# A change to a kernel

A Trainium2 kernel in raw Bass. Each change is traced through the code before it is run; then its result is given, and at the end why.

## The inputs

From the reference program:

~~~python
D_MODEL = 1024
BATCH = 1
SEQ = 512
DEPTH = 2
GRID_W = 64
CTX_LEN = 256
BRANCH_W = D_MODEL // 2
N_BRANCH = 3
M_HEADS = 4
M_DV = BRANCH_W // M_HEADS
M_DQK = M_DV // 2
M_CHUNK = 128
M_INIT = -1e30
POOL_GROUPS = 4
POOL_GC = BRANCH_W // POOL_GROUPS
POOL_WINDOWS = (2, 4, 8, 16)
NA_HEADS = 8
NA_DH = BRANCH_W // NA_HEADS
NA_KH = 8
NA_KW = 16
N_EXPERTS = 16
EXPERT_FF = D_MODEL
EC_FACTOR = 2
ROPE_BASE = 10000.0
RMS_EPS = 1e-6
N_MOD = 6
SPLIT_SIZES = (M_HEADS * M_DQK, M_HEADS * M_DQK, M_HEADS * M_DV, M_HEADS * M_DV, 4 * M_HEADS,
               POOL_GROUPS * POOL_GC, NA_HEADS * NA_DH, NA_HEADS * NA_DH, NA_HEADS * NA_DH,
               N_BRANCH * D_MODEL)
PROJ_W = sum(SPLIT_SIZES)
kernel_name = 'hybrid_mlstm_pool_natten_ecmoe_dit'
_drawn_inputs = setup_inputs
def setup_inputs(seed: int = 0) -> dict:
    key = jax.random.key(seed)
    ks = jax.random.split(key, 20)
    f32 = jnp.float32
    def nrm(k, shape, scale):
        return jax.random.normal(k, shape, f32) * scale
    D = D_MODEL
    lin = jnp.linspace(3.0, 6.0, M_HEADS, dtype=f32)
    gb_base = jnp.zeros((4, M_HEADS), f32).at[1].set(lin).at[3].set(lin)
    return {
        'x': nrm(ks[0], (BATCH, SEQ, D), 1.0),
        'c': nrm(ks[1], (BATCH, D), 1.0),
        'ctx': nrm(ks[2], (BATCH, CTX_LEN, D), 1.0),
        'c_ctx': nrm(ks[3], (D,), 1.0),
        'norm_gain': 1.0 + nrm(ks[4], (DEPTH, 4, D), 0.05),
        'ada_w': nrm(ks[5], (DEPTH, D, N_MOD * D), 0.5 * D ** -0.5),
        'ada_b': nrm(ks[6], (DEPTH, N_MOD * D), 0.02),
        'w_in': nrm(ks[7], (DEPTH, D, PROJ_W), D ** -0.5),
        'mlstm_gate_bias': gb_base[None] + nrm(ks[8], (DEPTH, 4, M_HEADS), 0.1),
        'pool_w': nrm(ks[9], (DEPTH, POOL_GROUPS, POOL_GC, POOL_GC), POOL_GC ** -0.5),
        'pool_scale': 1.0 + nrm(ks[10], (DEPTH, BRANCH_W), 0.1),
        'na_rpb': nrm(ks[11], (DEPTH, NA_HEADS, 2 * NA_KH - 1, 2 * NA_KW - 1), 0.1),
        'w_branch': nrm(ks[12], (DEPTH, N_BRANCH, BRANCH_W, D), BRANCH_W ** -0.5),
        'w_out': nrm(ks[13], (DEPTH, D, D), D ** -0.5),
        'router_w': nrm(ks[14], (DEPTH, D, N_EXPERTS), D ** -0.5),
        'w_gate': nrm(ks[15], (DEPTH, N_EXPERTS, D, EXPERT_FF), D ** -0.5),
        'w_up': nrm(ks[16], (DEPTH, N_EXPERTS, D, EXPERT_FF), D ** -0.5),
        'w_down': nrm(ks[17], (DEPTH, N_EXPERTS, EXPERT_FF, D), EXPERT_FF ** -0.5),
    }
def setup_inputs(seed=0):
    import zlib
    import numpy as np
    out = dict(_drawn_inputs(seed))
    spreads = {}
    factors = {'na_rpb': 3.789}
    for name, (base, spread) in spreads.items():
        noise = np.random.default_rng([zlib.crc32(name.encode()), seed]).standard_normal(out[name].shape)
        drawn = base * np.exp(spread * noise) if base else spread * noise
        out[name] = __import__('jax').numpy.asarray(drawn.astype(out[name].dtype))
    for name, factor in factors.items():
        out[name] = (out[name] * factor).astype(out[name].dtype)
    return out
~~~

## The kernel

This version passes the check below. Parts that the changes do not touch are left out, as marked.

~~~python
import concourse.bass as bass
from concourse import mybir
from contextlib import ExitStack
F32 = mybir.dt.float32
F32R = mybir.dt.float32r
U32 = mybir.dt.uint32
ALU = mybir.AluOpType
ACT = mybir.ActivationFunctionType
AX = mybir.AxisListType
D, S, CTX, DEPTH = 1024, 512, 256, 2
TOK = S + CTX
P = 128
KD = D // P
LT, CT = S // P, CTX // P
NT = LT + CT
# ... lines 16 to 23 left out
NE, FF = 16, 1024
# ... lines 25 to 30 left out
CI, CU, CL, CMF, CMB, CNM, CED, CCOS, CSIN, CSEL = 0, 128, 256, 384, 512, 640, 768, 832, 1088, 1344
# ... lines 32 to 64 left out
def build(nc, A, out):
    ctx = ExitStack()
    with ctx:
# ... lines 68 to 70 left out
        def sem(name):
            if name not in made:
                made[name] = ctx.enter_context(nc.semaphore(name))
            return made[name]
# ... lines 75 to 78 left out
        x_raw = sb("x_sb", NT * D)[:, :]
        x_sb = x_raw.rearrange("p (t d) -> p t d", t=NT)
# ... lines 81 to 84 left out
        zone = sb("zone", ZW)
# ... lines 86 to 119 left out
        ident = cst[:, CI:CI + P]
# ... lines 121 to 139 left out
        held = [x_raw[:, 4096:5120], x_raw[:, 5120:6144], cst[:, 128:1152], small[:, at[0]:at[0] + 1024]]
# ... lines 141 to 207 left out
        grow = cut(zone, 26900, "p (s d) -> p s d", 2048, s=2)
# ... lines 209 to 214 left out
        xn = cut(zone, 12288, "p (t d) -> p t d", 6144, t=NT)
# ... lines 216 to 229 left out
        aexp = cut(zone, 25900, "p (t e) -> p t e", NT * NE, t=NT)
        asum, arec = cut(zone, 26000, None, NT), cut(zone, 26010, None, NT)
        xe = cut(zone, 18432, None, 1024)
        gained_last = [x_raw[:, 4096:5120], x_raw[:, 5120:6144], zone[:, 16384:17408], zone[:, 17408:18432]]
# ... lines 234 to 239 stand in the diff
        xeT = cut(zone, 19456, "p (k c) -> p k c", 768, k=KD)
        gsil = cut(zone, 20224, None, 768)
        hidm = cut(zone, 20992, None, 768)
        hidL = cut(zone, 21760, "p (b g m) -> p b g m", 512, b=4, g=2)
        hidC = cut(zone, 22272, "p (b g m) -> p b g m", 256, b=2, g=4)
        ytm = cut(zone, 22528, None, 768)
# ... lines 246 to 252 stand in the diff
        rooms = [cut(area, o, "p (e k c) -> p e k c", 1024 * n, e=2 * n, k=KD) for area, o, n in ROOMS]
        pidx = cut(zone, 26700, None, 8).bitcast(U32)
        PAIRS_AT = {0: (0, None), 1: (1, 2), 2: (3, 4), 3: (5, 6), 4: (7, None)}
        def pair_ps(p):
# ... lines 257 to 260 left out
        def bank(j):
            return PS[j // 2][:, (j % 2) * 512:(j % 2) * 512 + 512]
        v_dram = [dram(f"v_dram{l}", (S, BW)) for l in range(DEPTH)]
        xn_dram = [dram(f"xn_dram{l}", (TOK, D)) for l in range(DEPTH)]
        x_dram = [dram(f"x_dram{l}", (S, D)) for l in range(DEPTH)]
# ... lines 266 to 286 left out
        moe_base = []
        for l in range(DEPTH):
# ... lines 289 to 302 left out
            moe_base.append(list(filled))
# ... lines 304 to 306 left out
        SPLITS = [(name, half) for name in ("qk", "v", "o", "kn", "qn", "vn", "pu") for half in HALVES.get(name, (0, 1))] \
# ... lines 308 to 316 left out
        def w_ready(s):
            return sem(f"w_ready{s}")
        released = {}
        def n1_dve(l, what, n):
            return 18 * l + {"rstd": n + n // 2 + 1, "xn": n + n // 2 + 2, "scale": 10, "low": 11 + n}[what]
# ... lines 322 to 369 left out
        def _(pe):
            mm, tr = nc.tensor.matmul, nc.tensor.transpose
            def unit(key):
                src, slot, count, _, _ = units[key]
                pe.wait_ge(w_ready(slot), 16 * count)
# ... lines 375 to 410 left out
            for l in range(DEPTH):
# ... lines 412 to 418 left out
                def early_columns(tiles=range(NT)):
                    for t in tiles:
                        if t % 2:
                            pe.wait_ge(sem("n1_dve"), n1_dve(l, "xn", t))
# ... lines 423 to 476 left out
                def gate_sums():
# ... lines 478 to 480 left out
                    mm(b7[:, 144:192], ones[:, :], lf[:, :, 0:24], start=True, stop=True).then_inc(sem("gate_pe"), 1)
                def gate_rows():
                    pe.wait_ge(sem("gate_dve"), gate_dve(l, "ga"))
                    tr(b7[0:64, 192:320], ga.rearrange("p r c -> p (r c)"), ident).then_inc(sem("gate_pe"), 1)
                def maxima_back():
                    pe.wait_ge(sem("gate_dve"), gate_dve(l, "cm"))
                    mm(b7[:, 320:384], amx[0:64, 0:1].to_broadcast([64, P]), ident[0:64, 0:64], start=True, stop=True)
                    tr(b7[:, 384:448], cm, ident[0:64, 0:64]).then_inc(sem("gate_pe"), 1)
                def u_rows():
                    pe.wait_ge(sem("gate_dve"), gate_dve(l, "gexp"))
                    tr(b7[0:64, 192:320], ucol.rearrange("p r c -> p (r c)"), ident).then_inc(sem("gate_pe"), 1)
# ... lines 492 to 812 left out
                def sums(t):
                    pe.wait_ge(sem("lg4"), l * PER["lg4"] + t + 1)
                    mm(bank(7)[:, t * NE:(t + 1) * NE], lg4[t % 2], cst[:, CSEL:CSEL + NE], start=True, stop=True)                        .then_inc(sem("logit"), 1)
# ... lines 816 to 877 left out
                pair = ident[0:2 * NE, 0:2 * NE]
                tr(bank(1)[0:ns, 0:2 * NE], tif[:, 0:ns], pair)
                for x in range(2):
                    for g in range(len(SETS[l])):
                        c = (1 + 2 * x + g) * 2 * NE
                        i = tr(bank(1)[:, c:c + 2 * NE], twide[:, x, g, :], pair)
# ... lines 884 to 888 left out
                def gather_T(e, add_):
                    pe.wait_ge(sem("xe_in"), l * PER["xe_in"] + 16 * e + 16 * (1 + add_))
                    pe.sem_inc(sem("turn"), 1)
                    for k in range(KD):
                        i = tr(PS[0][:, k * 128:k * 128 + ns], rows_of(k), ident[0:ns, 0:ns])
# ... lines 894 to 902 left out
                def in_half(s, gi, rows=None):
# ... lines 904 to 906 left out
                    for k in range(4 * (s % 2), 4 * (s % 2) + 4):
                        for j in range(G):
                            i = mm(bank(((2, 4), (3, 5))[s // 2][gi])[j * M:(j + 1) * M, 0:W], xeT[:, k, c0:c0 + M],
                                   w[k % 4][:, j * W:(j + 1) * W], start=(k == 0), stop=(k == KD - 1))
                    return i
                def unit_in(e, s):
                    held_one = not first and s == 0
                    pe.wait_ge(w_ready(s), e * 16 + 16 * (moe_base[l][s] + (0 if held_one else 1)))
                def out_half(s, gi, at_=None):
                    w = (slot_ap(s) if at_ is None else at_).rearrange("p (k n) -> p k n", k=4)
                    _, _, M, G, _ = SETS[l][gi]
                    W = D // G
                    for k in range(4 * (s % 2), 4 * (s % 2) + 4):
                        for j in range(G):
                            i = mm(bank((3, 5)[gi])[j * M:(j + 1) * M, 0:W],
                                   hidL[:, k % 4, k // 4, :] if gi == 0 else hidC[:, k % 2, k // 2, :],
                                   w[:, k % 4, j * W:(j + 1) * W], start=(k == 0), stop=(k == KD - 1))
                    return i
                def place(e, t):
                    pe.wait_ge(sem("oh_add"), 4 * e + (t + 1))
                    pe.sem_inc(sem("turn"), 1)
                    for j in range(2):
                        i = mm(bank(HOT_BANKS[t % 2][j]), oh[64 * j:64 * j + 64, t * P:(t + 1) * P],
                               ytm[64 * j:64 * j + 64, 0:512], start=True, stop=True)
                    i.then_inc(sem("oh_mm"), 1)
                def pair_T(p):
# ... lines 933 to 936 left out
                    for k in range(KD):
                        i = tr(pair_ps(p)[:, k * P:(k + 1) * P], pairs[p][:, 512 * (k // 4) + k % 4:512 * (k // 4) + 512:4], ident)
                    i.then_inc(sem("xe_T"), 1)
                def expert(e, hot, turns=(None, None)):
                    pe.wait_ge(sem("xeT"), l * PER["xeT"] + e + 1)
                    for s in (0, 2):
                        if s == 2 and hot and turns[0]:
                            pair_T(turns[0])
                        if s == 2:
                            pe.wait_ge(sem("ytm"), l * PER["ytm"] + e + 1)
                            pe.sem_inc(sem("turn"), 1)
                            if hot:
                                pe.wait_ge(sem("oh"), e + 1)
                                pe.sem_inc(sem("turn"), 1)
                        for half in range(2):
                            if hot and s == 2:
                                place(e, half)
                            use_held = not (first or hot) and s + half == 0
# ... lines 955 to 964 left out
                    if hot:
                        place(e, 2)
# ... lines 967 to 969 left out
                    if hot and turns[0]:
                        pe.wait_ge(sem("xp_a"), turns[0] + 1)
                    pe.wait_ge(sem("hid"), l * PER["hid"] + e + 2)
                    for b in range(4):
                        i = tr(bank(6)[:, b * P:(b + 1) * P], hidm[:, b:512:4] if near_rows(l) else hidm[:, b * P:(b + 1) * P], ident)
                    i.then_inc(sem("hid_T"), 1)
                    if hot:
                        place(e, 3)
                    if first:
# ... lines 979 to 981 left out
                        for b in range(2):
                            i = tr(bank(7)[:, b * P:(b + 1) * P], hidm[:, 512 + b * P:512 + (b + 1) * P], ident)
                        i.then_inc(sem("hid_Tc"), 1)
                    pe.wait_ge(sem("hidL"), l * PER["hidL"] + e + 1)
                    pe.sem_inc(sem("turn"), 1)
# ... lines 987 to 993 stand in the diff
                        pe.wait_ge(sem("hidC"), e + 1)
                        pe.sem_inc(sem("turn"), 1)
                        for s in (4, 5):
                            out_half(s, 1).then_inc(sem("unit_done"), 1)
                def last_expert(e):
# ... lines 999 to 1031 stand in the diff
                    for e, turns in PAIRS_AT.items():
                        expert(e, e > 0, turns)
                        if turns[1]:
                            pair_T(turns[1])
                with pe.Fori(0 if first else len(PAIRS_AT), NE if first else NE - 1) as e:
# ... lines 1037 to 1040 left out
        def _(act):
# ... lines 1042 to 1047 left out
            def split(l, h):
                _, slot, count, _, _ = units[(l,) + SPLITS[h]]
                act.wait_ge(w_ready(slot), 16 * count)
                A_(unit_hi(slot, ring_r), unit_lo(slot), ACT.Copy).then_inc(sem("w_hi"), 1)
            def ada_rows(l, g, b):
                act.wait_ge(sem("ada_done"), 12 * l + 4 * g + 4)
                A_(modr[g], bank(b).rearrange("p (u n) -> p u n", u=4), ACT.Copy).then_inc(sem("ada_rows"), 1)
# ... lines 1055 to 1063 left out
            for l in range(DEPTH):
# ... lines 1065 to 1069 left out
                def row_root(t):
                    link(A_(junk, x_sb[:, t, :], ACT.Square, accum_out=ssx[:, t:t + 1]))
                    A_(ssx[:, t:t + 1], ssx[:, t:t + 1], ACT.Sqrt, bias=epsc, scale=1.0 / D).then_inc(sem("n1_ss"), 1)
                def row_scaled(t):
                    act.wait_ge(sem("n1_dve"), n1_dve(l, "rstd", t))
                    A_(xn[:, t, :], x_sb[:, t, :], ACT.Copy, scale=rstd[:, t:t + 1]).then_inc(sem("n1_xn"), 1)
# ... lines 1076 to 1083 left out
                else:
                    A_(amx, epsc, ACT.Sqrt)
                    for t in range(NT + 1):
                        if t < NT:
                            act.wait_ge(sem(f"moe_in{t}"), 16)
                            link(A_(junk, xn[:, t, :], ACT.Square, accum_out=ss[:, t:t + 1]))
# ... lines 1090 to 1099 left out
                for k in range(KD):
# ... lines 1101 to 1105 left out
                    A_(hi_r[:, k, :], PS[N1_PS[l][k]][:, 0:TOK], ACT.Copy).then_inc(sem("h_hi"), 1)
                split(l, 2)
                act.wait_ge(sem("narrow"), l + 1)
                A_(part, PS[3][:, 0:TOK], ACT.Copy).then_inc(sem("part"), 1)
# ... lines 1110 to 1115 left out
                for t in range(NT):
                    act.wait_ge(sem("proj"), l * PER["proj"] + t + 1)
                    if t < nt(l):
                        A_(qk_tm[:, t, 0:256], bank(QK_BANKS[t])[:, 0:256], ACT.Copy, scale=DK ** -0.5)
                    A_(qk_tm[:, t, 256:512], bank(QK_BANKS[t])[:, 256:512], ACT.Copy).then_inc(sem("proj_out"), 1)
# ... lines 1121 to 1134 left out
                def turned(j):
# ... lines 1136 to 1138 left out
                    if c < nt(l):
                        A_(qT[:, :, c * P:(c + 1) * P], b4[:, 0:2, :], ACT.Copy)
                    A_(kT[:, :, c * P:(c + 1) * P], b4[:, 2:4, :], ACT.Copy).then_inc(sem("qkT"), 1)
# ... lines 1142 to 1218 left out
                for f in KN_ORDER[l]:
                    act.wait_ge(sem("np"), l * PER["np"] + g + 1)
                    A_(knT[:, f, :], PS[f][:, 0:TOK], ACT.Copy).then_inc(sem("np_out"), 1)
# ... lines 1222 to 1245 left out
                def rows_B(grp):
# ... lines 1247 to 1249 left out
                    A_(rowB[grp % 2], bank(6 + grp % 2)[:, 256:512], ACT.Copy).then_inc(sem("a_B"), 1)
# ... lines 1251 to 1253 left out
                for t in range(NT):
# ... lines 1255 to 1257 left out
                    A_(vstage[t % 2] if t < LT else vctx[:, t - LT, :], bank(VN_BANKS[t]), ACT.Copy).then_inc(sem("np_out"), 1)
# ... lines 1259 to 1261 left out
                for n in range(len(steps)):
# ... lines 1263 to 1268 left out
                    A_(prT[n % 2][0][:, lo:512], bank(4)[:, lo:512], ACT.Copy).then_inc(sem("a_pT0"), 1)
# ... lines 1270 to 1275 left out
                for n, f in enumerate(POOL_ORDER):
# ... lines 1277 to 1280 left out
                    act.drain().then_inc(sem("pu"), 1)
# ... lines 1282 to 1285 left out
                def branch_hi(b, k):
                    A_(br_hi(b)[:, k, 0:TW(l)], brT[:, b, k, 0:TW(l)], ACT.Copy).then_inc(sem("br_hi"), 1)
                def split_branch(q):
                    act.wait_ge(sem(f"mg_in{q % 2}"), 16 * (6 * l + q // 2 + 1))
                    A_(branch_w(q, True, ring_r), branch_w(q, False), ACT.Copy).then_inc(sem("w_hi"), 1)
# ... lines 1291 to 1293 left out
                for n in range(3 * KD):
# ... lines 1295 to 1309 left out
                    if n in (19, 21):
                        act.wait_ge(sem("x_back"), l * PER["x_back"] + 32)
                        A_(wo_hi(0, n // 21), wo_lo(0, n // 21, False), ACT.Copy).then_inc(sem("br_hi"), 1)
                def wout_hi(h):
                    act.wait_ge(w_ready(1), 16 * units[l, "wout", 1][2])
                    A_(wo_hi(1, h), wo_lo(1, h, False), ACT.Copy).then_inc(sem("br_hi"), 1)
                act.wait_ge(sem("mg_added"), (l + 1) * PER["mg_added"])
                for t in WA_ORDER[:1 + nt(l)]:
                    if t is None:
                        act.wait_ge(sem("end_dve"), end_dve(l, "acc7"))
                        A_(hi_r[:, KD - 1, 0:TW(l)], acc[:, KD - 1, 0:TW(l)], ACT.Copy).then_inc(sem("wa_hi"), 1)
                        wout_hi(0)
                        wout_hi(1)
                    else:
                        A_(hi_r[:, 0:KD - 1, t * P:(t + 1) * P], acc[:, 0:KD - 1, t * P:(t + 1) * P], ACT.Copy)\
                            .then_inc(sem("wa_hi"), 1)
                A_(amx, epsc, ACT.Sqrt)
                def x_half(t):
# ... lines 1328 to 1330 left out
                    A_(xT[t % 2][:, 0:4, :], bank(4).rearrange("p (k t) -> p k t", k=4), ACT.Copy).then_inc(sem("xT_a"), 1)
                def x_scaled(t):
# ... lines 1333 to 1335 left out
                    A_(xst[t % 2], x_sb[:, t, :], ACT.Copy, scale=rstx[:, t:t + 1]).then_inc(sem("xst"), 1)
# ... lines 1337 to 1341 left out
                def x_square(t):
                    act.wait_ge(sem("x_new"), l * PER["x_new"] + t + 1)
                    link(A_(yjunk, x_sb[:, t, :], ACT.Square, accum_out=ssx[:, t:t + 1]))
                    A_(ssx[:, t:t + 1], ssx[:, t:t + 1], ACT.Sqrt, bias=epsc, scale=1.0 / D).then_inc(sem("n2_ss"), 1)
                def quarters(t):
# ... lines 1347 to 1349 left out
                    A_(lg4[t % 2], bank(6)[:, 0:P], ACT.Copy).then_inc(sem("lg4"), 1)
# ... lines 1351 to 1372 left out
                for s in range(len(streams(l))):
                    act.wait_ge(sem("end_pe"), end_pe(l, ("grow0", "grow1")[s]))
                    i = A_(grow[:, s, :], PS[2 + s][:, :], ACT.Copy)
                i.then_inc(sem("end_act"), 1)
                ns = nslot[l]
                act.drain().then_inc(sem("ytm"), 1)
                def act_expert(e, turn=None):
# ... lines 1380 to 1392 left out
                    A_(hidL.rearrange("p b g m -> p (b g m)"), bank(6), ACT.Copy).then_inc(sem("hidL"), 1)
# ... lines 1394 to 1397 left out
                    i = A_(ytm[:, 0:512], bank(3), ACT.Copy, scale=gcur[:, 0:1])
                    if first:
                        i = A_(ytm[:, 512:768], bank(5)[:, 0:256], ACT.Copy, scale=gcur[:, 1:2])
                    i.then_inc(sem("ytm"), 1)
                def pair_in(p):
                    act.wait_ge(sem("xe_T"), l * PER["xe_T"] + 2 + p)
                    A_(*pair_copy(p), ACT.Copy).then_inc(sem("xp_a"), 1)
                if not first:
                    for e, turns in PAIRS_AT.items():
                        act_expert(e, turns[0])
                        if turns[1]:
                            pair_in(turns[1])
                with act.Fori(0 if first else len(PAIRS_AT), NE if first else NE - 1) as e:
# ... lines 1411 to 1429 stand in the diff
                    A_(ssx[:, 1:2], bank(6)[:, 0:1], ACT.Sqrt, bias=epsc, scale=1.0 / D).then_inc(sem("fix_act"), 1)
        @block.vector
        def _(dve):
            V = nc.vector
# ... lines 1434 to 1445 left out
            def in_scale(l, i):
                gcol = pcol[l][:, 16:48].rearrange("p (g k) -> p g k", g=4)
                link(V.tensor_tensor(cA[i], modc[l][:, 24 * i + 8:24 * i + 16, :],
                                     gcol[:, 2 * i, :].unsqueeze(2).to_broadcast([P, 8, 2]), ALU.mult))
            def first_scale(l, b):
# ... lines 1451 to 1455 left out
                link(V.tensor_tensor(cA[0].rearrange("p (q u) s -> p u q s", u=4), src[:, :, 2:4],
                                     gcol[:, 0, :].rearrange("p (q u) -> p u q", u=4).unsqueeze(3).to_broadcast([P, 4, 2, 2]), ALU.mult))
            def out_gain(l, i):
                gcol = pcol[l][:, 16:48].rearrange("p (g k) -> p g k", g=4)
                link(V.tensor_tensor(cG[i], modc[l][:, 24 * i + 16:24 * i + 24, :],
                                     gcol[:, 2 * i + 1, :].unsqueeze(2).to_broadcast([P, 8, 2]), ALU.mult))
            def add_experts(l, t):
                if l == 0:
                    dve.wait_ge(sem(f"moe_in{t}"), 16)
                if t == 0:
                    dve.drain()
                V.tensor_tensor(gained[t % 2], xn[:, t, :], grow[:, t // LT, :], ALU.mult)
                dve.wait_ge(sem("n3_ss"), l * PER["n3_ss"] + t + 1)
                link(V.reciprocal(rstd[:, t:t + 1], ss[:, t:t + 1]))
                V.scalar_tensor_tensor(x_sb[:, t, :], gained[t % 2], rstd[:, t:t + 1], x_sb[:, t, :], ALU.mult, ALU.add)\
# ... lines 1471 to 1482 left out
            for l in range(DEPTH):
# ... lines 1484 to 1492 left out
                def row_scaled(t):
# ... lines 1494 to 1496 left out
                    if t % 2:
                        V.tensor_scalar(xn[:, t, :], x_sb[:, t, :], rstd[:, t:t + 1], None, ALU.mult).then_inc(sem("n1_dve"), 1)
# ... lines 1499 to 1511 left out
                def low_parts(k):
                    dve.wait_ge(sem("h_hi"), l * PER["h_hi"] + k + 1)
                    if k == 0 and not first:
                        dve.wait_ge(sem("x_out"), 16 * LT)
                    V.tensor_tensor(lo_r[:, k, :], PS[N1_PS[l][k]][:, 0:TOK], hi_r[:, k, :].bitcast(F32), ALU.subtract)\
                        .then_inc(sem("n1_dve"), 1)
                for k in range(KD):
                    dve.wait_ge(sem("n1_T"), l * KD + k + 1)
                    V.tensor_scalar(PS[N1_PS[l][k]][:, S:TOK], PS[N1_PS[l][k]][:, S:TOK], cA[0][:, k, 1:2], cS(l, 0)[:, k, 1:2],
                                    ALU.mult, ALU.add).then_inc(sem("n1_colC"), 1)
# ... lines 1522 to 1535 left out
                for r in range(2):
                    i = V.scalar_tensor_tensor(steps4(gt1)[:, r], g4[:, r, :, 4:8], -1.0, g4[:, r, :, 4:8], ALU.mult, ALU.max)
# ... lines 1538 to 1541 left out
                dve.drain()
# ... lines 1543 to 1553 left out
                dve.drain().then_inc(sem("gate_dve"), 1)
# ... lines 1555 to 1560 left out
                dve.drain()
# ... lines 1562 to 1564 left out
                dve.drain()
# ... lines 1566 to 1569 left out
                dve.drain().then_inc(sem("gate_dve"), 1)
# ... lines 1571 to 1652 left out
                def fin(grp):
# ... lines 1654 to 1662 left out
                    V.tensor_tensor(dst, src, mul, ALU.mult).then_inc(sem("a_fin"), 1)
# ... lines 1664 to 1712 left out
                dve.drain()
                for n, gi in enumerate(POOL_ORDER):
# ... lines 1715 to 1726 left out
                    dve.drain()
# ... lines 1728 to 1743 left out
                for n in range(3 * KD):
# ... lines 1745 to 1751 left out
                    V.tensor_tensor(dst[:, 0:TW(l)], sg[f % 2][:, 0:TW(l)], PS[(f % 2) * 2][:, 0:TW(l)],
                                    ALU.mult).then_inc(sem("mg_free"), 1)
# ... lines 1754 to 1828 left out
                for j in range(8):
# ... lines 1830 to 1833 left out
                    if j % 4 == 3:
                        V.max_index(ti[:, o8:o8 + 8], tv[:, o8:o8 + 8], affT)
                        dve.drain()
# ... lines 1837 to 1845 left out
                for g, (s, c0, M, G, _) in enumerate(SETS[l]):
                    wv = twide.rearrange("p x g (j m) -> p x g j m", m=M)
                    V.tensor_copy(wv[:, 0, g], top_v[:, 0:M].unsqueeze(1).to_broadcast([2 * NE, G, M]))
                    for j in range(G):
                        i = V.tensor_scalar(wv[:, 1, g, j], tif[:, 0:M], float(G) if first else 1.0,
                                            float(j) if first else 0.0, ALU.mult, ALU.add)
# ... lines 1852 to 1866 left out
                else:
# ... lines 1868 to 1871 left out
                    dve.drain().then_inc(sem("icur"), 1)
                    V.tensor_copy(gval[:, 0, :], bank(1)[:, 32:48])
                    V.tensor_copy(idxf, bank(1)[:, 96:112]).then_inc(sem("icur"), 1)
                    dve.drain()
                    for j in range(2):
                        i = V.tensor_scalar(lrow_f[64 * j:64 * j + 64, :], idxf[64 * j:64 * j + 64, NE - 1:NE], 2.0, float(j), ALU.mult, ALU.add)
# ... lines 1878 to 1880 left out
                def modulate(ps):
                    for s, c0, cw in [(0, 0, 64)] + ([(1, 64, 32)] if first else []):
                        V.tensor_tensor(xeT[:, :, c0:c0 + cw], ps[:, :, c0:c0 + cw],
                                        eA[:, :, s:s + 1].to_broadcast([P, KD, cw]), ALU.mult)
                    dve.drain()
# ... lines 1886 to 1889 left out
                dve.drain().then_inc(sem("hid"), 1)
                if first:
                    dve.drain().then_inc(sem("hid_c"), 1)
# ... lines 1893 to 1899 left out
                def placed(e, t):
                    dve.wait_ge(sem("oh_mm"), 4 * e + (t + 1) - 4)
                    for j in range(2):
                        i = V.tensor_tensor(xn[:, t, 512 * j:512 * j + 512], xn[:, t, 512 * j:512 * j + 512],
                                            bank(HOT_BANKS[t % 2][j]), ALU.add)
                    i.then_inc(sem("oh_add"), 1)
                if not first:
                    dve.drain().then_inc(sem("oh"), 1)
                    dve.drain().then_inc(sem("oh_add"), 6)
                    dve.wait_ge(sem("fills_in"), 16 * NT + 16)
                def expert(e, col, hot, ps, ready=None):
# ... lines 1911 to 1916 left out
                    else:
                        dve.wait_ge(sem("ytm"), l * PER["ytm"] + e + 1)
                        V.tensor_copy(gcur[:, 0:1], gval[:, 0, col]).then_inc(sem("iprev"), 1)
                        if hot:
# ... lines 1921 to 1927 left out
                    V.tensor_tensor(hidm[:, 0:512], gsil[:, 0:512], bank(3), ALU.mult).then_inc(sem("hid"), 1)
                    if first:
                        dve.wait_ge(sem("unit_done"), 6 * e + 4)
                        dve.wait_ge(sem("gsil_c"), e + 1)
                        V.tensor_tensor(hidm[:, 512:768], gsil[:, 512:768], bank(5)[:, 0:256], ALU.mult)\
# ... lines 1933 to 1937 left out
                    else:
                        if hot:
                            placed(e, 2)
                            placed(e, 3)
                        V.tensor_copy(idx1, idxf[:, col])
                        dve.drain()
                        V.tensor_scalar(oh, iota, idx1, None, ALU.is_equal).then_inc(sem("oh"), 1)
# ... lines 1945 to 1949 left out
                if first:
                    with dve.Fori(0, NE) as e:
                        expert(e, bass.ds(e, 1), False, turned_ps)
                else:
                    expert(0, slice(0, 1), False, rooms[0][:, 0], 1)
                    dve.wait_ge(sem("unit_done"), l * PER["unit_done"] + 6)
                    V.memset(xn[:, 0:LT, :], 0.0)
                    dve.drain()
                    at_e = 0
                    for room, (_, _, n) in zip(rooms, ROOMS):
                        end_e = min(at_e + 2 * n, NE - 1)
                        with dve.Fori(max(at_e, 1), end_e) as e:
                            expert(e, bass.ds(e, 1), True, room[:, bass.ds(e - at_e, 1)].rearrange("p o k c -> p (o k) c"),
                                   len(pairs) if at_e else e)
                        at_e = end_e
# ... lines 1965 to 1997 stand in the diff
                    link(V.reciprocal(rstd[:, LT:LT + 1], ssx[:, 1:2]))
                    dve.wait_ge(sem("xe_in"), l * PER["xe_in"] + 32)
                    V.scalar_tensor_tensor(x15, g15, rstd[:, LT:LT + 1], x15, ALU.mult, ALU.add).then_inc(sem("fix_dve"), 1)
        @block.gpsimd
        def _(pool):
            G = nc.gpsimd
            def split(l, h, parts=1):
                slot = units[(l,) + SPLITS[h]][1]
                if h < 2:
                    pool.wait_ge(w_ready(slot), 16 * units[(l,) + SPLITS[h]][2])
# ... lines 2008 to 2017 left out
            for l in range(DEPTH):
                first = l == 0
                if not first:
                    pool.wait_ge(sem("n1_dve"), n1_dve(l, "xn", NT - 1))
# ... lines 2022 to 2031 left out
                def weighted(n):
# ... lines 2033 to 2035 left out
                    G.tensor_tensor(vws[n % 2], v_ext[:, (FW, BWD)[r][st]], xp1[:, r, 4 * st:4 * st + 4].unsqueeze(2)
                                    .to_broadcast([P, MH, 129]), ALU.mult).then_inc(sem("m_vw"), 1)
# ... lines 2038 to 2120 left out
                if not first:
# ... lines 2122 to 2130 left out
                    pool.wait_ge(sem("x_out"), 16 * LT * 2)
                    G.indirect_dma_start(x15, None, half_rows(x_dram[0]),
                                         bass.IndirectOffsetOnAxis(ap=lrow[:, 0:1], axis=0)).then_inc(sem("xe_in"), 16)
                    pool.wait_ge(sem("fix_dve"), 3)
                    pool.wait_ge(sem("x_out"), 16 * LT * 3)
# ... lines 2136 to 2139 left out
                pool.drain().then_inc(sem("ig_free"), 1)
# ... lines 2141 to 2161 left out
        def _(sp):
            last = [None] * 6
            def load(key):
# ... lines 2165 to 2169 left out
                sp.dma_start(dst.rearrange("p (k n) -> p k n", k=nk), src).then_inc(w_ready(slot), 16)
                last[slot] = released[key]
            for l in range(DEPTH):
# ... lines 2173 to 2199 left out
                for key in [k_ for k_ in units if k_[0] == l and k_[1] not in ("bg", "wout") and not early(k_)]:
# ... lines 2201 to 2206 left out
                    if key == (0, "ada", 0, 0):
                        sp.dma_start(x_sb[:, 0:LT, :], A["x"][0].rearrange("(t p) d -> p t d", p=P)).then_inc(sem("x_in"), 16)
                        sp.dma_start(x_sb[:, LT:NT, :], A["ctx"][0].rearrange("(t p) d -> p t d", p=P)).then_inc(sem("x_in"), 16)
# ... lines 2210 to 2239 left out
                for s, t0, t1 in [(0, 0, LT), (1, LT, NT)][:len(streams(l))]:
                    src = (A["x"][0], A["ctx"][0])[s] if l == 0 else x_dram[l]
                    sp.dma_start(x_sb[:, t0:t1, :], src.rearrange("(t p) d -> p t d", p=P)).then_inc(sem("x_back"), 16)
                def rows_src(src):
                    return src.rearrange("o (p k) n -> p (o k) n", p=P) if near_rows(l) else src.rearrange("o (k p) n -> p (o k) n", p=P)
                if l > 0:
                    rows = rows_src(A["w_gate"][l][0:1, 0:512, :])
                    sp.dma_start(x_raw[:, 4096:6144].rearrange("p (k n) -> p k n", k=2), rows[:, 0:2, :]).then_inc(sem("early_in"), 16)
# ... lines 2248 to 2255 left out
                def expert_unit(e, s, at_=None):
                    w, c = exp_src[s]
                    src = w[l][bass.ds(e, 1), c:c + 512, :]
                    if near_rows(l):
                        sp.dma_start(slot_ap(s) if at_ is None else at_, src.rearrange("o (p k) n -> p (o k n)", p=P)).then_inc(w_ready(s), 16)
                    else:
                        sp.dma_start(slot_ap(s).rearrange("p (k n) -> p k n", k=4),
                                     src.rearrange("o (k p) n -> p (o k) n", p=P)).then_inc(w_ready(s), 16)
                def keep_x(t):
                    sp.wait_ge(sem("x_new"), l * PER["x_new"] + t + 1)
                    sp.dma_start(x_dram[0][t * P:(t + 1) * P, :], x_sb[:, t, :]).then_inc(sem("x_out"), 16)
# ... lines 2267 to 2269 left out
                for s in range(6):
                    if s < 3:
                        sp.wait_ge(sem(last[s][0]), last[s][1])
                    elif s == 4 and l > 0:
                        keep_x(LT - 1)
# ... lines 2275 to 2286 stand in the diff
                            sp.wait_ge(sem(f"xn_out{x}"), l * PER["xn_out"] + 8 * nt(l))
                        sp.wait_ge(sem("logit"), l * PER["logit"] + nt(l))
                        if l == 0:
                            sp.wait_ge(sem("xe_in"), 16)
                    if s in (0, 2):
                        w, e = exp_src[s][0], (l if s == 0 else 0)
                        sp.dma_start(slot_ap(s)[:, 0:2048].rearrange("p (k n) -> p k n", k=2),
                                     rows_src(w[l][e:e + 1, 0:512, :])[:, 0:2, :]).then_inc(w_ready(s), 16)
                    else:
                        expert_unit(0, s)
                if near_rows(l):
                    sp.dma_start(iota, A["iota"]).then_inc(sem("fills_in"), 16)
                def refill(e, n=6, s0=0):
                    for s in range(s0, n):
                        sp.wait_ge(sem("unit_done"), l * PER["unit_done"] + 6 * e + (s - 5))
# ... lines 2302 to 2316 stand in the diff
                    for j in range(3):
                        load((l + 1, "ada", l + 1, j))
                if l == 0:
                    for t in range(nt(l)):
                        if t % LT == 0:
                            sp.wait_ge(sem(("y_lat", "y_ctx")[t // LT]), 16 * NE)
                        sp.dma_start(xn[:, t, :], moe_dram[t // LT][t % LT * P:(t % LT + 1) * P, :]).then_inc(sem(f"moe_in{t}"), 16)
                if l + 1 < DEPTH:
# ... lines 2325 to 2328 left out
                    for t in range(LT):
                        sp.wait_ge(sem("x_tile"), l * PER["x_tile"] + t + 1)
                        sp.dma_start(x_dram[l + 1][t * P:(t + 1) * P, :], x_sb[:, t, :]).then_inc(sem("x_out"), 16)
            for t in range(LT):
                sp.wait_ge(sem("x_tile"), (DEPTH - 1) * PER["x_tile"] + t + 1)
                sp.dma_start(out[0, t * P:(t + 1) * P, :], x_sb[:, t, :]).then_inc(sem("x_out"), 16)
            sp.wait_ge(sem("x_out"), 16 * LT * 3)
# ... lines 2336 to 2338 left out
def kernel(**inputs):
# ... lines 2340 to 2349 left out
    arrays["iota"] = np.tile(np.arange(S, dtype=np.float32)[None], (P, 1))
# ... lines 2351 to 2356 left out
~~~

## The check

Each version is built for the chip and then run in the instruction-level simulator with its race detector on. The run must end, and the outputs must be finite and agree with the reference within bounds. A version can fail by a data race, a semaphore race, a deadlock, NaN or inf, wrong values, a read of memory that it has not written, or a refusal by the build. The simulator fills memory that was never written with NaN and refuses most reads of bytes that still belong to an earlier tile.

## Change 1, to the kernel above

~~~diff
--- before.py
+++ after.py
@@ -234,6 +234,7 @@
         lrow = cut(zone, 26710, None, 1).bitcast(U32)
         lrow_f = cut(zone, 26712, None, 1)
         x15, sum15, y15, g15, grow15 = [cut(zone, 29744 + 512 * i, None, 512) for i in range(5)]
+        oh15 = y15
         both_halves = cut(zone, 32304, None, P)
         ohT = cut(zone, 32432, "p (t m) -> p t m", 4 * 64, t=LT)
         gained = [cut(zone, 19456 + 1024 * i, None, 1024) for i in range(2)]
@@ -246,7 +247,7 @@
         oh = cut(zone, 23296, None, S)
         iota = cut(zone, 28976, None, S)
         idxf, idx1 = cut(zone, 26620, None, NE), cut(zone, 26640, None, 1)
-        FIRST_DOWN = {4: x_raw[:, 0:4096], 5: zone[:, 12288:16384]}
+        FIRST_DOWN = {5: zone[:, 12288:16384]}
         HOT_BANKS = ((4, 5), (0, 1))
         ROOMS = ((zone, 29744, 3), (zone, 23808, 2), (zone, 16384, 2), (zone, 27928, 1))
         pairs = [area[:, o + 1024 * i:o + 1024 * i + 1024] for area, o, n in ROOMS for i in range(n)]
@@ -987,7 +988,7 @@
                     for s in (4, 5):
                         pe.wait_ge(w_ready(s), e * 16 + 16 * (moe_base[l][s] + 1))
                         pe.sem_inc(sem("turn"), 1)
-                        i = out_half(s, 0, None if first or hot else FIRST_DOWN[s])
+                        i = out_half(s, 0, None if first or hot else FIRST_DOWN.get(s))
                         if not first:
                             i.then_inc(sem("unit_done"), 1)
                     if first:
@@ -999,33 +1000,35 @@
                     pe.wait_ge(sem("xeT"), l * PER["xeT"] + e + 1)
                     pe.wait_ge(sem("ytm"), l * PER["ytm"] + e + 1)
                     pe.wait_ge(sem("oh"), e + 1)
+                    def sum_rows(t):
+                        if t == 0:
+                            pe.wait_ge(sem("fix_act"), 1)
+                        pe.wait_ge(sem("oh_add"), 4 * e + 3 + t)
+                        for j in range(2):
+                            i = mm(bank(7)[64 * j:64 * j + 64, :], ohT[:, t, :], xn[:, t, 512 * j:512 * j + 512],
+                                   start=(t == 0), stop=(t == LT - 1))
+                        return i
                     for s in range(4):
-                        if s < 2:
-                            place(e, 2 * s)
-                            place(e, 2 * s + 1)
-                        if s == 3:
-                            pe.wait_ge(sem("oh"), e + 2)
+                        place(e, s)
+                        if s == 1:
+                            pe.wait_ge(sem("fix_dve"), 1)
                             for t in range(LT):
-                                i = tr(bank(7)[:, 64 * t:64 * t + 64], oh[0:64, t * P:(t + 1) * P], ident[0:64, 0:64])
+                                i = tr(bank(6)[:, 64 * t:64 * t + 64], oh15[0:64, t * P:(t + 1) * P], ident[0:64, 0:64])
                             i.then_inc(sem("fix_pe"), 1)
+                        if s > 1:
+                            sum_rows(s - 2)
                         unit_in(e, s)
                         in_half(s, 0).then_inc(sem("unit_done"), 1)
-                    pe.wait_ge(sem("fix_act"), 1)
-                    pe.wait_ge(sem("oh_add"), 4 * e + 6)
-                    for t in range(LT):
-                        for j in range(2):
-                            i = mm(bank(4)[64 * j:64 * j + 64, :], ohT[:, t, :], xn[:, t, 512 * j:512 * j + 512],
-                                   start=(t == 0), stop=(t == LT - 1))
-                    i.then_inc(sem("fix_pe"), 1)
+                    sum_rows(2)
                     pe.wait_ge(sem("hid"), l * PER["hid"] + e + 2)
                     for b in range(4):
                         i = tr(bank(6)[:, b * P:(b + 1) * P], hidm[:, b:512:4], ident)
                     i.then_inc(sem("hid_T"), 1)
+                    sum_rows(3).then_inc(sem("fix_pe"), 1)
                     pe.wait_ge(sem("hidL"), l * PER["hidL"] + e + 1)
                     for s in (4, 5):
                         pe.wait_ge(w_ready(s), e * 16 + 16 * (moe_base[l][s] + 1))
                         out_half(s, 0).then_inc(sem("unit_done"), 1)
-                    pe.wait_ge(sem("fix_dve"), 1)
                     pe.wait_ge(sem("fix_act"), 3)
                     mm(bank(6)[:, 0:1], both_halves, ssx[:, 0:1], start=True, stop=True).then_inc(sem("fix_pe"), 1)
                 if not first:
@@ -1411,19 +1414,23 @@
                     act_expert(e)
                 if not first:
                     e = NE - 1
-                    for t in range(LT):
+                    def sum_square(t):
                         act.wait_ge(sem("oh_add"), 4 * e + 3 + t)
                         link(A_(junk, xn[:, t, :], ACT.Square, accum_out=ss[:, t:t + 1]))
+                    act.wait_ge(sem("fix_pe"), 1)
+                    A_(ohT.rearrange("p t m -> p (t m)"), bank(6)[:, 0:256], ACT.Copy).then_inc(sem("fix_act"), 1)
+                    sum_square(0)
+                    sum_square(1)
                     act.wait_ge(sem("unit_done"), l * PER["unit_done"] + 6 * e + 2)
                     act.wait_ge(sem("hid"), l * PER["hid"] + e + 1)
                     A_(gsil[:, 0:512], bank(2), ACT.Silu).then_inc(sem("gsil"), 1)
+                    sum_square(2)
+                    sum_square(3)
                     A_(ss[:, 0:LT], ss[:, 0:LT], ACT.Sqrt, bias=epsc, scale=1.0 / D).then_inc(sem("n3_ss"), 1)
-                    act.wait_ge(sem("fix_pe"), 1)
-                    A_(ohT.rearrange("p t m -> p (t m)"), bank(7)[:, 0:256], ACT.Copy).then_inc(sem("fix_act"), 1)
                     act.wait_ge(sem("hid_T"), l * PER["hid_T"] + e + 1)
                     A_(hidL.rearrange("p b g m -> p (b g m)"), bank(6), ACT.Copy).then_inc(sem("hidL"), 1)
                     act.wait_ge(sem("fix_pe"), 2)
-                    A_(sum15, bank(4), ACT.Copy).then_inc(sem("fix_act"), 1)
+                    A_(sum15, bank(7), ACT.Copy).then_inc(sem("fix_act"), 1)
                     act.wait_ge(sem("fix_dve"), 2)
                     A_(junk[:, 0:512], y15, ACT.Square, accum_out=ssx[:, 0:1]).then_inc(sem("fix_act"), 1)
                     act.wait_ge(sem("fix_pe"), 3)
@@ -1965,33 +1972,34 @@
                     e = NE - 1
                     dve.wait_ge(sem("ytm"), l * PER["ytm"] + e + 1)
                     V.tensor_copy(gcur[:, 0:1], gval[:, 0, e:e + 1])
+                    V.tensor_copy(idx1, idxf[:, e:e + 1])
+                    dve.drain()
+                    V.tensor_scalar(oh15, iota, idx1, None, ALU.is_equal).then_inc(sem("fix_dve"), 1)
                     for t in range(LT):
                         placed(e, t)
-                    V.tensor_copy(idx1, idxf[:, e:e + 1])
-                    dve.drain()
-                    V.tensor_scalar(oh, iota, idx1, None, ALU.is_equal).then_inc(sem("oh"), 1)
-                    for j in range(2):
-                        V.tensor_copy(grow15[64 * j:64 * j + 64, :], grow[64 * j:64 * j + 64, 0, 512 * j:512 * j + 512])
-                        V.tensor_copy(both_halves[64 * j:64 * j + 64, 64 * (1 - j):64 * (1 - j) + 64], ident[64 * j:64 * j + 64, 64 * j:64 * j + 64])
-                        i = V.tensor_copy(both_halves[64 * j:64 * j + 64, 64 * j:64 * j + 64], ident[64 * j:64 * j + 64, 64 * j:64 * j + 64])
-                    i.then_inc(sem("fix_dve"), 1)
-                    for t in range(LT):
-                        V.tensor_tensor(gained_last[t], xn[:, t, :], grow[:, 0, :], ALU.mult)
+                        if t == 0:
+                            for j in range(2):
+                                V.tensor_copy(grow15[64 * j:64 * j + 64, :], grow[64 * j:64 * j + 64, 0, 512 * j:512 * j + 512])
+                                V.tensor_copy(both_halves[64 * j:64 * j + 64, 64 * (1 - j):64 * (1 - j) + 64], ident[64 * j:64 * j + 64, 64 * j:64 * j + 64])
+                                V.tensor_copy(both_halves[64 * j:64 * j + 64, 64 * j:64 * j + 64], ident[64 * j:64 * j + 64, 64 * j:64 * j + 64])
+                        if t < LT - 1:
+                            dve.wait_ge(sem("oh_add"), 4 * e + 3 + t)
+                            V.tensor_tensor(gained_last[t], xn[:, t, :], grow[:, 0, :], ALU.mult)
                     dve.wait_ge(sem("unit_done"), l * PER["unit_done"] + 6 * e + 4)
                     dve.wait_ge(sem("gsil"), l * PER["gsil"] + e + 1)
                     V.tensor_tensor(hidm[:, 0:512], gsil[:, 0:512], bank(3), ALU.mult).then_inc(sem("hid"), 1)
+                    dve.wait_ge(sem("oh_add"), 4 * e + 6)
+                    V.tensor_tensor(gained_last[LT - 1], xn[:, LT - 1, :], grow[:, 0, :], ALU.mult)
                     dve.wait_ge(sem("n3_ss"), l * PER["n3_ss"] + 1)
                     link(V.reciprocal(rstd[:, 0:LT], ss[:, 0:LT]))
                     def x_last(t):
-                        dve.wait_ge(sem(f"moe_in{t}"), 32)
                         V.scalar_tensor_tensor(x_sb[:, t, :], gained_last[t], rstd[:, t:t + 1], x_sb[:, t, :], ALU.mult, ALU.add)\
                             .then_inc(sem("x_tile"), 1)
-                    for t in range(LT - 1):
+                    for t in range(LT):
                         x_last(t)
                     dve.wait_ge(sem("unit_done"), l * PER["unit_done"] + 6 * e + 6)
                     dve.wait_ge(sem("fix_act"), 2)
                     V.scalar_tensor_tensor(y15, bank(3), gcur[:, 0:1], sum15, ALU.mult, ALU.add).then_inc(sem("fix_dve"), 1)
-                    x_last(LT - 1)
                     dve.wait_ge(sem("fix_dve"), 2)
                     V.tensor_tensor(g15, y15, grow15, ALU.mult)
                     dve.wait_ge(sem("fix_act"), 4)
@@ -2275,12 +2283,10 @@
                         for x in range(2):
                             sp.wait_ge(sem(f"xn_out{x}"), l * PER["xn_out"] + 8 * nt(l))
                         sp.wait_ge(sem("logit"), l * PER["logit"] + nt(l))
+                        expert_unit(0, 4)
                         expert_unit(0, 5, FIRST_DOWN[5])
-                        sp.wait_ge(sem("x_out"), 16 * LT * 2)
-                        expert_unit(0, 4, FIRST_DOWN[4])
-                        for x in (5, 4):
-                            sp.wait_ge(w_ready(x), 16 * (moe_base[l][x] + 1))
-                            expert_unit(1, x)
+                        sp.wait_ge(w_ready(5), 16 * (moe_base[l][5] + 1))
+                        expert_unit(1, 5)
                         break
                     elif s == 4:
                         for x in range(2):
@@ -2302,15 +2308,9 @@
                         sp.sem_inc(sem("turn"), 1)
                         expert_unit(e, s)
                 if l > 0:
-                    refill(1, 4, 1)
-                with sp.Fori(1 if l == 0 else 2, NE if l == 0 else NE - 1) as e:
+                    refill(1, 5, 1)
+                with sp.Fori(1 if l == 0 else 2, NE) as e:
                     refill(e)
-                if l > 0:
-                    refill(NE - 1, 5)
-                    for t in range(LT):
-                        if t == 2:
-                            refill(NE - 1, 6, 5)
-                        sp.dma_start(x_sb[:, t, :], x_dram[0][t * P:(t + 1) * P, :]).then_inc(sem(f"moe_in{t}"), 16)
                 for s in range(6):
                     last[s] = ("unit_done", l * PER["unit_done"] + 6 * NE - 5 + s)
                 if l + 1 < DEPTH:
~~~

### Trace

1. Hunks in order.
 - `oh15 = y15`: a new name for zone 30768..31280.
 - `FIRST_DOWN` loses key 4 (`x_raw[:, 0:4096]`, which is x_sb tiles 0..3), and `out_half` uses `.get(s)`.
 - PE `last_expert`: the one-hot transposes move to bank 6 and read `oh15`. The sums go to bank 7 in four `sum_rows` pieces. The waits on `oh` e+2 and on a late `fix_dve` go.
 - ACT: the squares are split around the Silu, the ohT copy comes first, and sum15 is read from bank 7.
 - DVE: oh15 is built first, gained_last is interleaved with `placed`, and the `moe_in` 32 wait is removed.
 - SP prologue: expert 0 unit 4 goes to slot 4. The wait on `x_out` 16*LT*2 and the early load of expert 1 unit 4 are removed.
 - SP refills: `refill(1, 5, 1)`, the loop runs to NE, and the x_sb reload from x_dram[0] is removed.

2. oh15 bytes. Zone 30768 lies in ROOMS[0] (29744..32816), which serves experts 0..5 and was read by DVE in its earlier loop. The write `V.tensor_scalar(oh15, iota, idx1...)` follows on DVE after a drain covering idx1. All 512 columns are written, and PE reads `oh15[0:64]` after `fix_dve` 1. The later `y15` write to the same bytes follows `fix_act` 2, which follows the transposes. The new name is ordered on both sides.

3. `oh` itself. DVE no longer overwrites it, so place(15, t) reads expert 14's one-hot undisturbed. `oh` e+1 is still awaited and the removed increment has no remaining printed waiter.

4. fix counts. fix_dve: oh15 1, y15 2, x15 3. ACT waits 2 and pool waits 3, both still correct. fix_pe: transposes 1, sum_rows(3) 2, halves matmul 3, matching ACT's waits 1, 2, 3. fix_act: ohT 1, sum15 2, square 3, root 4, matching PE's 1 and 3 and DVE's 2 and 4.

5. oh_add, with e=15. The seed is 6 and experts 1..14 add 56, giving 62. placed(15,0) makes 63 = 4*15+3+0, and placed(15,3) makes 66. sum_rows(t) waits 63+t, so each reads a finished xn tile. DVE's own waits are 63, 64, 65 and then 66. place(15,3) waits 64, which is placed(15,1), so bank pair (0,1) has been read out.

6. Could the new interleave deadlock? PE s=1 needs fix_dve 1, which DVE gives before any placed. PE s=2 needs fix_act 1, and ACT gives it straight after fix_pe 1. placed(15,2) needs the s=2 matmuls, issued before sum_rows(0). sum_rows(2) needs 65, reachable without unit 4. DVE then waits unit_done +4 and gsil. ACT's gsil needs unit_done +2 and squares 0 and 1. No cycle appears.

7. PSUM. Bank 6 was last read by ACT for expert 14's hidL, which PE awaited. Its new ohT read finishes before fix_act 1, and PE's hid_T writes come later. Bank 7 holds two open groups, j=0 on partitions 0-63 and j=1 on 64-127. The Trainium skill's PSUM page makes the clearing region a bank times the written quadrants, so the two groups do not clear one another. place uses banks 4, 5, 0, 1 and in_half uses 2 and 3, so nothing else starts in bank 7 meanwhile. ACT reads bank 7 after fix_pe 2.

8. w_ready for slots 4 and 5. Slot 4: expert 0 is load base+1. `refill(1, 5, 1)` then loads expert 1 after unit_done 6*1+4-5 = 5, which is exactly expert 0's s=4. Slot 5: expert 0 goes to FIRST_DOWN[5], and expert 1 to the slot after `w_ready(5)` base+1. The loop from 2 to 15 refills all six. PE's e*16+16*(base+1) agrees on the first, a middle and the last trip. Expert 0's slot 4 load now stands after the logit wait and without the x_out wait. Slot 4's earlier user is in left-out lines.

9. x_sb contents. With key 4 gone and the reload gone, x_sb tiles 0..3 still hold the values after x_new. So x_last uses the right numbers, provided that its in-place write does not meet other accesses.

10. Which accesses are those? `keep_x(t)` issues `sp.dma_start(x_dram[0][...], x_sb[:, t, :]).then_inc(sem("x_out"), 16)`, an asynchronous read of x_sb. `x_last(t)` writes `x_sb[:, t, :]` on DVE. In the passing code SP waited `x_out` 16*LT*2, then wrote FIRST_DOWN[4]; the reload followed, and DVE waited `moe_in` 32. All three links are removed.

11. Does another link remain? DVE before x_last waits on ytm, oh_mm, oh_add, unit_done, gsil, n3_ss and its own `link`; none derives from x_out. The earlier DVE wait `x_out` 16*LT concerns the layer-0 stores only. Pool waits `x_out` 16*LT*2 before the x15 gather, and DVE meets that through `xe_in` +32, but that wait stands after all four x_last calls. SP's final `x_out` 16*LT*3 is later still. On the printed lines no completion count of keep_x precedes the write.

12. Could queue order close it? Later expert loads share SP's queue, and their w_ready reaches PE and then DVE. The Trainium skill's DMA page says that within one queue of one engine a later completion implies that an earlier descriptor has finished reading, so the chip would very probably be safe here. The same page names the completion semaphore as the ordering that a kernel author has, and says completion is not FIFO per issuing engine. A semaphore-based detector then sees an unordered read and write of x_sb.

13. A second consequence. The out stores also increment `x_out`, and they start after x_tile, which no longer depends on the keep_x counts. Pool's wait for 16*LT*2 can thus mix keep_x and out-store increments. This is met after the x_sb pair, because the out stores follow x_last.

14. Weighing. PSUM, counts and refills close. The open place is the DVE write of `x_sb[:, t, :]` in x_last against the keep_x DMA read, with the x_out mixing behind it. In time, the DMA has long finished, so values should be right, and a pass is possible if the detector credits queue order or a left-out line waits. The forecast is a data race on x_sb tile 0 as the first fault.

Verdict before the run: it fails with a data race (chance of passing: 30 in 100).

### Result

The version passed the check. It also gave the right result on a Trainium2 chip.

## Why change 1 passed

A near version failed with a data race:

~~~text
RaceCondition: Single-core race (core 0)
READ(zone) without proper synchronization with prior op WRITE(zone) which is DVE instruction #1371, but this READ is only synchronized with DVE instructions through #1369.
Prior Instruction I-13119 : DVE TensorTensor wait:S[oh_mm]>=60 out=[dt.float32@zone_set+15360:[[32816, 128], [1, 512]]] in=[dt.float32@zone_set+15360:[[32816, 128], [1, 512]], dt.float32@ps0_set:[[1024, 128], [1, 512]]] op=AluOpType.add 
Current Instruction I-13124 : DVE TensorTensor out=[dt.float32@zone_set+17408:[[32816, 128], [1, 1024]]] in=[dt.float32@zone_set+15360:[[32816, 128], [1, 1024]], dt.float32@zone_set+26900:[[32816, 128], [1, 1024]]] op=AluOpType.mult 
~~~

From that version to this one:

~~~diff
--- before.py
+++ after.py
@@ -1989,4 +1989,5 @@
                     dve.wait_ge(sem("gsil"), l * PER["gsil"] + e + 1)
                     V.tensor_tensor(hidm[:, 0:512], gsil[:, 0:512], bank(3), ALU.mult).then_inc(sem("hid"), 1)
+                    dve.wait_ge(sem("oh_add"), 4 * e + 6)
                     V.tensor_tensor(gained_last[LT - 1], xn[:, LT - 1, :], grow[:, 0, :], ALU.mult)
                     dve.wait_ge(sem("n3_ss"), l * PER["n3_ss"] + 1)
~~~

The place where this could most easily break is DVE reading its own fresh sum. `placed(e, 3)` adds into `xn[:, 3, :]`, and `gained_last[LT - 1]` reads that tile. What keeps it right is `dve.wait_ge(sem("oh_add"), 4 * e + 6)`, which is 66 for e=15. The seed of 6 and 56 from experts 1 to 14 give 62, and the four `placed` calls reach 66. The increment sits on the second half's add.

The near version lacks that line. Its message names the pair: the add at zone+15360 (12288 + 3*1024) waiting `oh_mm` >= 60, and the multiply writing zone+17408, which is `gained_last[3]`. The message's "through #1369" likely marks the last add of tile 2, covered by the wait for 65. The rule is in the message and on the VectorE page: program order and the DRAIN do not make a same-engine read after write safe. That page also measured one intervening DVE op removing the stale read, and the `hidm` multiply stands between here; no chip run of the near version is shown.

For x_sb, the `keep_x` stores precede the later expert loads on SP's queue. PE's `w_ready` waits and DVE's `unit_done` wait therefore likely carry the order to `x_last`. The DMA page says that an earlier descriptor on one engine's queue has finished reading by then.

The trace in hindsight. Step 12 went wrong. It found the right chain, then dismissed it with "A semaphore-based detector then sees an unordered read and write of x_sb", assuming without support that the detector gives no credit for queue order. Step 11's "no completion count of keep_x precedes the write" is true of `x_out` but does not settle the case, because `keep_x` only reads x_sb. Both transfers span 128 partitions, so by the DMA page all 16 engines take part. The load behind `unit_in(e, 3)` with e=15 was issued after `keep_x(LT - 1)`, and DVE waits `unit_done` 6*e+4 before `x_last`. That was readable in the print.

Step 13's "can thus mix" likely fails by the same chain: the DMA page makes each engine's semaphore increment land only after that engine's earlier writes, so once the load behind `unit_in(e, 3)` is counted in full the `keep_x` stores and their counts have landed, and the out stores start only after `x_last`. Queue order on each engine alone would not show this, since the count sums all 16 engines. The passing version showed no such fault.

Step 5 counted 63, 64, 65 and 66 correctly. It treated them as readiness and did not say that DVE's waits guard its own writes, which was the near version's fault.

To carry over. When a change drops a completion wait between a DMA's read and a later write, follow later loads on the same queue and engines to the writer before calling a race. When DVE work is interleaved, check that each DVE read of a just-written tile has a semaphore wait or an explicit drain covering that write.
